# A change to a kernel

A Trainium2 kernel in raw Bass. Each change is traced through the code before it is run; then its result is given, and at the end why.

## The inputs

From the reference program:

~~~python
D_MODEL = 1024
BATCH = 1
SEQ = 256
DEPTH = 2
GRID_W = 64
CTX_LEN = 256
N_MIXERS = 4
Q_BLOCK = 128
ROPE_BASE = 10000.0
EPS = 1e-6
ADA_CHUNKS = 6
RET_HEADS = 4
RET_DK = D_MODEL // RET_HEADS
RET_DV = 2 * RET_DK
RET_CHUNK = 128
DIFF_HEADS = 8
DIFF_DH = D_MODEL // (2 * DIFF_HEADS)
DIFF_DV = 2 * DIFF_DH
NA_HEADS = 16
NA_DH = D_MODEL // NA_HEADS
NA_WIN_H = 8
NA_WIN_W = 16
MLA_HEADS = 16
MLA_Q_RANK = 256
MLA_KV_RANK = 128
MLA_NOPE = 64
MLA_ROPE = 32
MLA_V = 64
MLA_QK = MLA_NOPE + MLA_ROPE
FFN_HIDDEN = -(-8 * D_MODEL // (3 * 256)) * 256
N_MIXERS_2 = 2
D_FF = 4 * D_MODEL
CONV_WIDTH = 31
CONV_DIM = D_MODEL
MLSTM_INNER = 2 * D_MODEL
MLSTM_HEADS = 4
MLSTM_HEAD_DIM = MLSTM_INNER // MLSTM_HEADS
QKV_CONV_WIDTH = 5
CHUNK = 128
N_A = (DEPTH + 1) // 2
N_B = DEPTH // 2
ALPHA = (2 * DEPTH) ** 0.25
BETA = (8 * DEPTH) ** -0.25
LN_EPS = 1e-5
_drawn_inputs = setup_inputs
def setup_inputs(seed=0):
    out = dict(first_inputs(seed))
    for name, value in second_inputs(seed + 1).items():
        if name != "x":
            out[name + "_2"] = value
    return out
def setup_inputs(seed=0):
    import zlib
    import numpy as np
    out = dict(_drawn_inputs(seed))
    spreads = {}
    factors = {'ret_norm_g': 8.0,
     'diff_q_norm_g': 8.0,
     'diff_k_norm_g': 8.0,
     'diff_lambda': 8.0,
     'diff_subln_g': 24.052,
     'ada_b_2': 2.995,
     'conv_b_pw1_2': 8.0,
     'conv_b_dw_2': 8.0,
     'conv_ln_g_2': 35.719,
     'conv_ln_b_2': 41.824,
     'conv_b_pw2_2': 22.635,
     'ml_b_conv_2': 8.0,
     'ml_b_o_2': 26.115,
     'ml_gn_g_2': 28.546,
     'ml_skip_2': 28.586}
    for name, (base, spread) in spreads.items():
        noise = np.random.default_rng([zlib.crc32(name.encode()), seed]).standard_normal(out[name].shape)
        drawn = base * np.exp(spread * noise) if base else spread * noise
        out[name] = __import__('jax').numpy.asarray(drawn.astype(out[name].dtype))
    for name, factor in factors.items():
        out[name] = (out[name] * factor).astype(out[name].dtype)
    return out
~~~

## The kernel

This version passes the check below. Parts that the changes do not touch are left out, as marked.

~~~python
import math
from contextlib import ExitStack
import numpy as np
import concourse.bass as bass
from concourse import mybir
P = 128
D = 1024
LAT = 256
CTX = 256
TOK = LAT + CTX
DC = D // P
GRID_W = 64
RET_HEADS, RET_DK, RET_DV = 4, 256, 512
DIFF_HEADS, DIFF_DH, DIFF_DV = 8, 64, 128
FFN = 2816
# ... lines 16 to 22 stand in the diff
CONV_PITCH = GRID_W + 2 * CONV_PAD
CONV_ALL = (LAT + CTX) // GRID_W
CONV_IN = CONV_ALL * CONV_PITCH
CONV_RING = 3
ML_INNER, ML_HEADS, ML_DH, ML_TAPS = 2048, 4, 512, 5
MLC = ML_INNER // P
ML_IN = LAT + CTX + 2 * (ML_TAPS - 1)
ML_OUT = ML_IN - (ML_TAPS - 1)
# ... lines 31 to 35 left out
PHASES = [("ret_qk", 16), ("ret_v", 16), ("ret_g", 16), ("ret_out", 16), ("ffn0_in", 44), ("ffn0_out", 22),
          ("diff_q", 8), ("diff_k", 8), ("diff_v", 8), ("diff_out", 8), ("ffn1_in", 44), ("ffn1_out", 22),
          ("pw1", 16), ("pw2", 8),
# ... lines 39 to 47 left out
COUNT = dict(PHASES)
# ... lines 49 to 79 left out
SHARED = {"conv_w_hi_done": ("decay_exp", RET_HEADS),
# ... lines 81 to 133 left out
          "sel_in": ("decay_in", 32),
          "mask_in": ("vecs_in", 32),
          "xcl_back": ("diff_tab_in", 32),
          "x_back": ("x_first", 16),
# ... lines 138 to 143 stand in the diff
for _name, _count in VEC_LAYOUT:
    VEC[_name] = _n
    _n += _count
N_VEC = _n
def program(nc, weights, ada, c_rows_d, x_t, ctx2_t, vecs_d, consts_d, ret_rope_d, ret_decay_d, diff_tab_d, lam_d,
# ... lines 149 to 154 left out
    MUL, ADD, SUB, MAX, MIN = ALU.mult, ALU.add, ALU.subtract, ALU.max, ALU.min
    ctx = ExitStack()
    with ctx:
# ... lines 158 to 165 left out
        H_AT, ARENA, TMP_AT, CONST_AT = 64 * K, 96 * K, 192 * K, 202 * K
        HHI = at("h_hi", [P, DC, TOK], H_AT, F32R)
        HLO = at("h_lo", [P, DC, TOK], H_AT + 16 * K, F32R)
        TMP = at("tmp", [P, 2560], TMP_AT)
        IDENT = at("ident", [P, P], CONST_AT)
        ONES = at("ones", [P, P], CONST_AT + 512)
        MOD = at("mod", [P, 4 * 2 * ADA_TILES], CONST_AT + 1024)
        VECS = at("vecs", [P, N_VEC], CONST_AT + 1024 + 1536)
        FUSE_AT = CONST_AT + 1024 + 1536 + 4 * ((N_VEC + 7) // 8 * 8)
        FUSE = at("fuse", [P, 6 * DC], FUSE_AT)
        CELL = at("cell", [P, 2], FUSE_AT + 6 * DC * 4)
# ... lines 177 to 196 left out
        RSTAT = at("ret_stat", [P, 64], H_AT + 30 * K)
# ... lines 198 to 219 left out
        DCOL = at("diff_col", [P, 256], ARENA + 88 * K)
# ... lines 221 to 238 left out
        CLO = at("conv_in_lo", [P, CONV_RING, CONV_IN], ARENA + 18 * K, F32R)
        CZ = at("conv_z", [P, 8, TOK], ARENA + 32 * K)
        CACC = at("conv_acc", [P, 4, TOK], ARENA + 48 * K)
        WDHI = at("conv_w_hi", [P, 8 * CONV_W], ARENA + 92 * K, F32R)
# ... lines 243 to 248 stand in the diff
        MLO = at("mlp_lo", [P, MLP_HALF_C, TOK], ARENA + 32 * K, F32R)
        MHI1 = at("mlp1_hi", [P, 2 * MLP_HALF_C, LAT], ARENA, F32R)
        MLO1 = at("mlp1_lo", [P, 2 * MLP_HALF_C, LAT], ARENA + 32 * K, F32R)
        ZD = at("z_down", [P, 2, 2, 512], ARENA + 64 * K)
# ... lines 253 to 289 left out
        GT = X[0:32, 5:7, LAT:TOK]
# ... lines 291 to 303 left out
        M_PAD, M_ACC = TMP[:, 0:ML_IN], TMP[:, 520:520 + ML_OUT]
# ... lines 305 to 321 left out
        PS = [ctx.enter_context(nc.psum_tensor(f"bank{i}", [P, 512], F32)) for i in range(8)]
        sems = {}
        def S(name):
            held = SHARED[name][0] if name in SHARED else name
            if held not in sems:
                sems[held] = ctx.enter_context(nc.semaphore(held))
            return sems[held]
        def N(name, n):
            return (SHARED[name][1] if name in SHARED else 0) + n
        raw_full = [S(f"raw_full{s}") for s in range(SLOTS)]
        ada_full = [S(f"ada_full{s}") for s in range(2)]
        def vec(name, c=0, n=1):
            return VECS[:, VEC[name] + c:VEC[name] + c + n]
# ... lines 335 to 341 left out
        def tmp(i, n=512):
            return TMP[:, 512 * i:512 * i + n]
# ... lines 344 to 358 left out
        def bank_ready(eng, ph, o, group=0):
# ... lines 360 to 362 left out
            else:
                eng.wait_ge(S("tile_done"), FIRST[ph] + COUNT[ph] // groups * (group + 1))
        class Chain:
            def __init__(self, eng, sem):
                self.eng, self.sem, self.at = eng, sem, 0
            def __call__(self, ins):
                self.at = self.at + 1
                ins.then_inc(self.sem, 1)
# ... lines 371 to 377 left out
        def _(sp):
# ... lines 379 to 443 left out
            def next_rows():
                sp.wait_ge(S("ret_y_lo_done"), 16)
# ... lines 446 to 582 left out
        def _(pe):
            mm = nc.tensor.matmul
# ... lines 585 to 606 left out
            def half_cols(ph, hi, lo, ready, ready_base, bank_left, j, tail, steps):
                g0, n = FIRST[ph], COUNT[ph]
                for k in range(n - tail):
                    slot = (g0 + k) % SLOTS
                    pe.wait_ge(S("w_lo_done"), g0 + k + 1)
                    pe.wait_ge(S(ready), ready_base + k + 1)
                    for o in range(DC):
                        if k == 0 and bank_left is not None:
                            bank_left(o)
                        last = split_mm(PS[o][:, :], w(slot, o * P, P), (hi[:, k, :], lo[:, k, :]), k == 0,
                                        k == n - tail - 1)
                        if k == n - tail - 1 and o < DC - 1:
                            last.then_inc(S("bank_done"), 1)
                    last.then_inc(S("tile_done"), 1)
                pe.wait_ge(S("w_lo_done"), g0 + n)
                pe.wait_ge(S(ready), ready_base + n)
                def end_chunk(st, c):
                    cols = STREAMS[st][1]
                    for k in range(n - tail, n):
                        last = split_mm(PS[4 * st + c // 2][:, STREAMS[c % 2][1]], w((g0 + k) % SLOTS, c * P, P),
                                        (hi[:, k, cols], lo[:, k, cols]), k == n - tail, k == n - 1)
                    return last
                for c in range(DC):
                    pe.wait_ge(S("x_part"), N("x_part", DC * j + c // 2 + 1))
                    end_chunk(0, c).then_inc(S("lat_bank"), 1)
                for c in range(DC):
                    pe.wait_ge(S("x_part"), N("x_part", DC * j + 4 + c // 2 + 1))
                    last = end_chunk(1, c)
                    if c < DC - 1:
                        last.then_inc(S("ctx_bank"), 1)
                    else:
                        last.then_inc(S("tile_done"), tail)
                    steps(c)
# ... lines 640 to 658 left out
            def ln_steps(i, j, xbase):
                if i == 1:
                    pe.wait_ge(S("lat_upd"), N("lat_upd", DC * (j + 1)))
                    for c in range(DC):
                        last = mm(PS[0][:, L_COLS], ONES[:, :], X[:, c, L_COLS], start=c == 0, stop=c == DC - 1)
                    last.then_inc(S("lat_sum"), 1)
                elif i >= 3:
                    lat_square_sum(i - 3, 1, j)
                if i == DC - 1:
                    for n in range(DC - 3, DC):
                        lat_square_sum(n, 1, j)
                    for c in range(DC):
                        pe.wait_ge(S("x_upd"), xbase + c + 1)
                        last = mm(PS[3][:, L_COLS], ONES[:, :], X[:, c, C_COLS], start=c == 0, stop=c == DC - 1)
                    last.then_inc(S("ln_sum_done"), 1)
# ... lines 674 to 752 left out
            def square_sums(q, T, bank):
                for c in range(DC):
                    square_sum(q, T, bank, c)
# ... lines 756 to 816 left out
            def ret_turn(h, t):
# ... lines 818 to 825 left out
                last.then_inc(S("on_t_done"), 1)
# ... lines 827 to 939 left out
            def do_turn(i):
# ... lines 941 to 945 left out
                for h in heads:
                    pe.wait_ge(S("d_scaled"), h + 1)
# ... lines 948 to 982 left out
            pe.wait_ge(S("std_done"), 4)
# ... lines 984 to 993 left out
            def pw1_tile(t):
# ... lines 995 to 997 left out
                for k in range(DC):
                    last = split_mm(PS[pw1_bank(t)][:, :], w((FIRST["pw1"] + t) % SLOTS, k * P, P),
                                    (HHI[:, k, :], HLO[:, k, :]), k == 0, k == DC - 1)
                last.then_inc(S("tile_done"), 1)
            def conv_taps(p):
                pe.wait_ge(S("conv_diag_done"), p + 1)
                pe.wait_ge(S("cin_lo_done"), N("cin_lo_done", p + 1))
                if p >= 2:
                    pe.wait_ge(S("conv_z_done"), p - 1)
                out = PS[conv_bank(p)][:, :].rearrange("p (r w) -> p r w", w=GRID_W)
                for j in range(PE_TAPS[p]):
                    first = CONV_W - PE_TAPS[p] + j
                    last = split_mm(out, (CDHI[:, p % 2, j, :], CDLO[:, p % 2, j, :]),
# ... lines 1011 to 1021 stand in the diff
                pe.wait_ge(S("h_lo_done"), 4 * DC + k + 1)
                for s in range(LOOKAHEAD):
                    last = split_mm(PS[pw1_bank(s)][:, :], w((FIRST["pw1"] + s) % SLOTS, k * P, P),
                                    (HHI[:, k, :], HLO[:, k, :]), k == 0, k == DC - 1)
                    if k == DC - 1:
                        last.then_inc(S("tile_done"), 1)
            for t in range(LOOKAHEAD, 16):
                pw1_tile(t)
                if t == LOOKAHEAD:
# ... lines 1031 to 1045 stand in the diff
                tok = slice(t * P, (t + 1) * P)
                for kk in range(2):
                    k = 2 * s + kk
                    last = split_mm(PS[2 * t + half][:, :], (hi[:, k, tok], lo[:, k, tok]),
                                    w(slot, 512 * kk, 512), k == 0, stop and kk == 1)
# ... lines 1051 to 1158 left out
            def gate_product(n, f, bank, hi, lo, first, last):
                a = LAT + 32 * (f % 8)
                both, high = (XR[:, GATE_ROWS[n][f // 8], a:a + m] for m in (32, 16))
                if last:
                    mm(PS[bank][0:16, :], high, lo, start=False, stop=False)
                    ins = mm(PS[bank][0:32, :], both, hi, start=False, stop=True)
                else:
                    mm(PS[bank][0:32, :], both, hi, start=first, stop=False)
                    ins = mm(PS[bank][0:16, :], high, lo, start=False, stop=False)
                ins.then_inc(S("gate_mm"), 1)
# ... lines 1169 to 1380 left out
        def _(act):
            def f(out, in_, func, **kw):
                return nc.scalar.activation(out, in_, func, **kw)
# ... lines 1384 to 1392 left out
            def weights_only(ph, less=0):
                tiles(act, COUNT[ph] - less, SLOTS, lambda t, i, s: hi_ahead(ph, t, s))
# ... lines 1395 to 1399 left out
            def squares(q, T, z, ready, ready_base, bank=0):
                f(CELL[:, 1:2], ONES[:, 0:1], ACT.Sqrt)
                for c in range(DC):
                    act.wait_ge(S(ready), ready_base + c + 1)
                    if c >= 2:
                        act.wait_ge(S("sq_used"), q * DC + c - 1)
                    f(tmp(3 + c % 2, T), z[:, c, 0:T], ACT.Square).then_inc(S("sq_done"), 1)
                std(q, T, bank, 1 if bank else 0)
# ... lines 1408 to 1504 left out
            f(C_ROWS[:, 2:4, :], C_ROWS[:, 2:4, :], ACT.Silu).then_inc(S("silu_c_done"), 1)
            for t in range(16):
                hi_ahead("ret_qk", t, t)
                act.wait_ge(S("qk_lat"), t + 1)
                f(QK[:, t, LAT:TOK], PS[t % 8][:, LAT:TOK], ACT.Copy).then_inc(S("qk_free"), 1)
            def rv_copies(g):
                for t in (1, 3):
                    bank_ready(act, "ret_v", t, g)
                    f(RV[:, t, 512 * g:512 * (g + 1)], PS[4 * (g % 2) + t][:, :], ACT.Copy).then_inc(S("rv_act"), 1)
# ... lines 1514 to 1520 left out
            def ret_gate(t, i, s):
                hi_ahead("ret_g", t, s)
                act.wait_ge(S("tile_done"), t + (FIRST["ret_g"] + 1))
                f(RG[:, t, :], PS[s % 8][:, :], ACT.Silu).then_inc(S("rg_free"), 1)
# ... lines 1525 to 1531 left out
            def ret_root(h, t):
                n, st = 4 * h + t, 16 * t
                act.wait_ge(S("ret_var"), n + 1)
                f(RSTAT[:, st + 9:st + 10], RSTAT[:, st + 8:st + 9], ACT.Sqrt).then_inc(S("ret_std"), 1)
            def ret_normed(h, t):
                n, st = 4 * h + t, 16 * t
                act.wait_ge(S("ret_nmr"), n + 1)
                if n >= 2:
                    act.wait_ge(S("on_t_done"), n - 1)
                f(ON[:, t % 2, :], PS[3 + t][:, :], ACT.Identity, scale=RSTAT[:, st + 10:st + 11],
                  bias=RSTAT[:, st + 11:st + 12]).then_inc(S("on_done"), 1)
            def ret_high(c):
                f(YHI[:, c, :], RG[:, c, :], ACT.Copy).then_inc(S("ret_y_hi_done"), 1)
            act.wait_ge(S("log_gamma_done"), 1)
# ... lines 1546 to 1555 left out
            act.wait_ge(S("score_done"), 3 * RET_HEADS)
# ... lines 1557 to 1574 left out
            def ffn(layer, T, q, m, x0):
# ... lines 1576 to 1582 left out
                def tile(t, i, s):
                    hi_ahead(ph, t, s)
                    p = i * 4 + s // 2
                    if s % 2 == 0:
                        act.wait_ge(S("tile_done"), t + (FIRST[ph] + 1))
                        act.wait_ge(S(f"ffn{layer}_g_free"), p + 3)
                        f(tmp(3 + s // 2 % 2, T), PS[s][:, 0:T], ACT.Silu).then_inc(S(f"ffn{layer}_a_free"), 1)
                    else:
                        act.wait_ge(S(f"ffn{layer}_g_free"), p + 5)
                        f(fhi[:, p, 0:T], tmp(s // 2 % 2, T), ACT.Copy).then_inc(S("f_hi_done"), 1)
# ... lines 1593 to 1596 left out
                shift = shifts(2, 0)
                for t in range(FFN_C):
                    hi_ahead("ffn1_out", t, t)
                    c = t - CTX2_AT
                    if 0 <= c < DC:
                        act.wait_ge(S("c4_raw"), N("c4_raw", c + 1))
                        f(HHI[:, c, C_COLS], hbuf(c)[:, C_COLS], ACT.Identity, bias=shift(c, 1)).then_inc(S("c4_hi"), 1)
            ffn(0, TOK, 1, 1, 0)
            rms_halves(2, 2, 1, 8, shifts(1, 0), lambda n: hi_ahead("diff_q", n - LOOKAHEAD, n - LOOKAHEAD))
            def d_square(g, i):
# ... lines 1607 to 1610 left out
                f(DSQ[:, n % 2, :], PS[D_BANKS[g][i]][:, :], ACT.Square).then_inc(S("dtok_sq"), 1)
            def d_roots(g, part):
                act.wait_ge(S("dtok_sum"), 4 * g + 2 * part + 2)
                cols = d_root(g, 2 * part, 2)
                f(cols, cols, ACT.Sqrt, scale=1.0 / DIFF_DH, bias=vec("eps", 0)).then_inc(S("dtok_std"), 1)
            def d_copies(g):
                for b in range(4):
                    act.wait_ge(S("dtok_turn"), 4 * g + b + 1)
                    dst = DQ[:, 2 * b:2 * b + 2, :].rearrange("p h n -> p (h n)") if g == 0 else DK[:, 4 * (g - 1) + b, :]
                    f(dst, PS[D_BANKS[g][b]][:, :], ACT.Copy).then_inc(S("dtok_copy"), 1)
            def v_copies(g):
                for i in (1, 3):
                    d_ready(act, g, i)
                    f(DV[:, i, 512 * (g - 3):512 * (g - 2)], PS[D_BANKS[g][i]][:, :], ACT.Copy).then_inc(S("v_free"), 1)
# ... lines 1625 to 1644 left out
            def d_exps(u):
                for m in range(2):
# ... lines 1647 to 1650 left out
                    f(DE[:, u % 2, m, :], PS[D_SCORE[u % 2][m]][:, :], ACT.Exp, scale=-1.0,
                      bias=DCOL[:, col:col + 1], accum_out=(D_S0, D_S1)[m][:, u:u + 1]).then_inc(S("d_exp"), 1)
            def d_pt_copy(a):
# ... lines 1654 to 1656 left out
                f(DPT[:, a % 2, :], PS[D_TURN[a % 2]][:, :], ACT.Copy).then_inc(S("d_pt"), 1)
# ... lines 1658 to 1661 left out
            def d_root_of(i, cols):
                act.wait_ge(S("d_var"), i + 1)
                f(D_VAR[:, cols], D_VAR[:, cols], ACT.Sqrt).then_inc(S("d_std"), 1)
            def do_high(i):
# ... lines 1666 to 1668 left out
                f(DOHI[:, heads[0]:heads[0] + n, :].rearrange("p h n -> p (h n)"), PS[bank][:, 0:n * LAT], ACT.Copy,
                  scale=DCOL[:, 1:2]).then_inc(S("do_hi_done"), 1)
# ... lines 1671 to 1676 left out
            for u in range(2, 17):
                if u < 16:
                    d_exps(u)
                else:
                    f(CELL[:, 1:2], ONES[:, 0:1], ACT.Sqrt)
# ... lines 1682 to 1693 left out
            weights_only("diff_out")
            f(WDHI[:, :], vec("w_dw", 0, 8 * CONV_W), ACT.Copy).then_inc(S("conv_w_hi_done"), 1)
            ffn(1, LAT, 3, 3, 16)
            h_hi(4, LAT, shifts(2, 0))
            def conv_diag(p):
                if p >= 2:
                    act.wait_ge(S("conv_pe_done"), p - 1)
                for j in range(PE_TAPS[p]):
                    tap = p * CONV_W + CONV_W - PE_TAPS[p] + j
# ... lines 1703 to 1708 stand in the diff
                hi_ahead("pw1", t, t)
                if t == 0:
                    conv_diag(0)
                if t % 2 == 0:
                    act.wait_ge(S("tile_done"), FIRST["pw1"] + t + 1)
                    if p >= 2:
# ... lines 1715 to 1720 stand in the diff
                        act.wait_ge(S("conv_pe_done"), p - CONV_RING + 1)
# ... lines 1722 to 1728 stand in the diff
                    act.wait_ge(S("cz_lo_done"), c - 1)
                own(f(tmp(c % 2), CZ[:, c, :], ACT.Silu, scale=vec("conv_ln_g", c), bias=vec("conv_ln_b", c)))
                f(HHI[:, c, :], tmp(c % 2), ACT.Copy).then_inc(S("cz_hi_done"), 1)
            weights_only("pw2", 1)
            def mlp(j, T, q, m, ln):
                if j == 0:
                    ln_halves("pw2", q, m, 2, ln, fused_shift)
                mhi = MHI if j == 0 else MHI1
                for n, (ph, ph_out, done) in enumerate(MLP_PARTS[j]):
                    before = done + 8 * (2 * j + n)
                    def tile(t, i, s):
# ... lines 1740 to 1744 left out
                        f(mhi[:, t, 0:T], tmp(3 + s % 2, T), ACT.Square).then_inc(S("m_hi_done"), 1)
                    tiles(act, COUNT[ph], 8, tile)
                    if j:
                        for t in range(COUNT[ph_out] - LOOKAHEAD):
                            hi_ahead(ph_out, t, t)
                    else:
                        weights_only(ph_out, n)
# ... lines 1752 to 1755 left out
                for t in range(2):
                    act.wait_ge(S("tok_var"), N("tok_var", t + 1))
                    f(ZCOL[:, t, 2:3], ZCOL[:, t, 1:2], ACT.Sqrt, bias=vec("eps", 1)).then_inc(S("tok_std"), 1)
            mlp(0, TOK, 5, 5, 1)
            for n in range(COUNT["up"]):
# ... lines 1761 to 1768 left out
                if kind == "x":
                    act.wait_ge(S("tile_done"), FIRST["up"] + n + 1)
                    f(XMHI[:, t, :], PS[t % 4][:, :], ACT.Copy).then_inc(S("up_hi_done"), 1)
                elif kind == "z":
                    act.wait_ge(S("tile_done"), FIRST["up"] + n + 1)
                    f(MZ[:, t, :], PS[t % 4][:, 0:LAT], ACT.Silu).then_inc(S("z_free"), 1)
# ... lines 1775 to 1790 left out
            def ml_v_copies(g):
                for t in (1, 3):
                    bank_ready(act, "ml_v", t, g)
                    f(MV[:, t, 512 * g:512 * (g + 1)], PS[4 * (g % 2) + t][:, :], ACT.Copy).then_inc(S("v_done"), 1)
            def vt_hi(c):
# ... lines 1796 to 1798 left out
                f(VHI[:, :], PS[c // 4 % 2 * 4][:, :], ACT.Copy).then_inc(S("vt_done"), 1)
# ... lines 1800 to 1818 left out
            def x_hi(k):
                act.wait_ge(S("tile_done"), FIRST["ml_o"] + 48 + k + 1)
                f(XMHI[:, k, :], XC[:, k, :], ACT.Copy).then_inc(S("xc_hi_done"), 1)
# ... lines 1822 to 1839 left out
            def k_copies(g):
# ... lines 1841 to 1847 left out
                for o in range(4):
                    bank_ready(act, "ml_k", o, g)
                    if o % 2:
                        f(MK[:, 4 * g + o, :], PS[4 * (g % 2) + o][:, :], ACT.Copy).then_inc(S("k_done"), 1)
                    f(KHI[:, o, :], PS[4 * (g % 2) + o][:, :], ACT.Copy).then_inc(S("k_hi"), 1)
# ... lines 1853 to 1857 left out
            def rb_copies(n0, n1):
                for n in range(n0, n1):
                    act.wait_ge(S("rb_mm"), n + 1)
                    f(X[:, n, LAT:TOK], PS[1 + n % 2][:, 0:LAT], ACT.Copy).then_inc(S("rb_copy"), 1)
# ... lines 1862 to 1901 left out
            def gn_root(q, heads):
                act.wait_ge(S("ret_var"), 17 + q)
                var = gn_part(GN_VAR, heads)
                f(var, var, ACT.Sqrt).then_inc(S("ret_std"), 1)
            def gn_normed(q, heads):
                act.wait_ge(S("ret_nmr"), 17 + q)
                for h in heads:
                    z = MH[:, 0, 512 * h:512 * (h + 1)]
                    f(z, z, ACT.Identity, scale=GN_RSTD[:, h:h + 1], bias=GN_NMR[:, h:h + 1]).then_inc(S("hn_done"), 1)
            gn_root(0, range(3))
            gn_normed(0, range(3))
            def copy_gate_row(n):
                act.wait_ge(S("g_rows"), N("g_rows", n + 1))
                f(gate_row(n // 2, n % 2), halves(PS[(0, 2, 1, 3)[n]][:, :]), ACT.Copy).then_inc(S("g_copied"), 1)
            def y_hi(c):
                act.wait_ge(S("ml_y_raw"), c + 1)
                f(MYHI[:, c, :], tmp(c % 4, LAT), ACT.Copy).then_inc(S("ml_y_hi"), 1)
# ... lines 1919 to 1958 left out
            for g in range(4):
                act.wait_ge(S("f1_raw"), N("f1_raw", g + 1))
                f(HHI[:, 2 * g:2 * g + 2, P:LAT], FRAW[1][:, 2 * g:2 * g + 2, :], ACT.Copy).then_inc(S("f1_hi"), 1)
            mlp(1, LAT, 7, 7, 3)
        @block.vector
        def _(dve):
# ... lines 1965 to 1970 left out
            def lo_ahead(ph, t, s):
                n0 = FIRST[ph] + LOOKAHEAD
                lo(t + n0, (n0 + s) % SLOTS)
            def ada_product(a, tile, area):
                junk, _, rows = area
                for st in range(2):
                    ins = V.scalar_tensor_tensor(junk[:, :] if st == 0 else tile, tile, 1.0, rows[:, st, :], MUL, MUL,
# ... lines 1978 to 1993 left out
            def weights_only(ph, n_ada=0, g0=0, area=None, less=0):
                def both(t, i, s):
                    lo_ahead(ph, t, s)
                    ada_tile(t, i, s, SLOTS, g0, area)
                tiles(dve, n_ada, SLOTS, both)
                tiles(dve, COUNT[ph] - less - n_ada, SLOTS, lambda t, i, s: lo_ahead(ph, t + n_ada, s + n_ada))
# ... lines 2000 to 2009 left out
            def inverse_std(q, T):
                dve.wait_ge(S("std_done"), q + 1)
# ... lines 2012 to 2041 left out
            def part_residual(ph, layer, gate, tail):
                for o in range(DC):
                    if o < DC - 1:
                        dve.wait_ge(S("bank_done"), BANKS_BEFORE[ph, 0] + o + 1)
                    else:
                        dve.wait_ge(S("tile_done"), FIRST[ph] + COUNT[ph] - tail)
# ... lines 2048 to 2058 left out
            def ctx_residual(ph, c, layer, gate, j):
                if c < DC - 2:
                    dve.wait_ge(S("ctx_bank"), N("ctx_bank", (DC - 1) * j + c // 2 * 2 + 2))
                else:
                    dve.wait_ge(S("tile_done"), FIRST[ph] + COUNT[ph])
# ... lines 2064 to 2067 left out
            def ctx_inverse(q):
                dve.wait_ge(S("std_done"), q + 1)
# ... lines 2070 to 2075 left out
            def lat_lo(c, j, shift):
                dve.wait_ge(S("lat_hi"), N("lat_hi", DC * j + c + 1))
                V.scalar_tensor_tensor(HLO[:, c, L_COLS], hbuf(c)[:, L_COLS], shift(c, 0),
                                       HHI[:, c, L_COLS].bitcast(F32), ADD, SUB).then_inc(S("lat_lo"), 1)
            def ctx_modulate(m, scale, shift, low=None):
                for c in range(DC + 1):
# ... lines 2082 to 2087 left out
                    if g >= 0:
                        dve.wait_ge(S("h_hi_done"), m * DC + g + 1)
                        V.scalar_tensor_tensor(HLO[:, g, C_COLS], hbuf(g)[:, C_COLS], shift(g, 1),
                                               HHI[:, g, C_COLS].bitcast(F32), ADD, SUB).then_inc(S("h_lo_done"), 1)
                    if low and c in (4, 7):
                        low(5 + c // 7)
            def rms_halves(ph, q, m, j, x0, layer, gate, scale, shift, low=None):
# ... lines 2095 to 2116 left out
                ctx_modulate(m, scale, shift, low)
            def ln_halves(ph, q, m, j, ln, layer, gate, scale, shift):
                part_residual(ph, layer, gate, 2)
                lo_ahead(ph, COUNT[ph] - 2, COUNT[ph] - 2)
# ... lines 2121 to 2127 left out
                own(V.tensor_scalar(tmp(2)[:, L_COLS], PS[0][:, L_COLS], 1.0 / D, None, MUL))
                for c in range(DC):
                    V.tensor_tensor(X[:, c, L_COLS], X[:, c, L_COLS], tmp(2)[:, L_COLS], SUB).then_inc(S("lat_centered"), 1)
# ... lines 2131 to 2136 left out
                lat_inverse(j)
                for c in range(5):
                    if c < 4:
                        lat_raw(c, j, scale)
# ... lines 2141 to 2147 stand in the diff
                for c in range(4, DC + 1):
                    if c < DC:
                        lat_raw(c, j, scale)
                    if c > 4:
                        lat_lo(c - 1, j, shift)
                dve.wait_ge(S("z_centered"), DC * (ln + 1))
                ctx_inverse(q)
                ctx_modulate(m, scale, shift)
            def layer_norm(ln, q, T, z, sum_bank=0):
                dve.wait_ge(S("ln_sum_done"), ln + 1)
                own(V.tensor_scalar(tmp(2, T), PS[sum_bank][:, 0:T], 1.0 / D, None, MUL))
                for c in range(DC):
                    V.tensor_tensor(z[:, c, 0:T], z[:, c, 0:T], tmp(2, T), SUB).then_inc(S("z_centered"), 1)
                dve.wait_ge(S("z_centered"), DC * (ln + 1))
                inverse_std(q, T)
            def log_sigmoid(q, x, a, e, u, l, t1, out, weights=None):
# ... lines 2164 to 2170 left out
                own(V.tensor_tensor(e, e, t1, SUB))
# ... lines 2172 to 2204 left out
            for t in range(16):
# ... lines 2206 to 2213 left out
                V.tensor_tensor(rot[64:128, :], ps[0:64, 0:LAT], ROPE[0:64, 1, par, :], MUL).then_inc(S("qk_lat"), 1)
# ... lines 2215 to 2230 left out
            dve.sem_inc(S("log_gamma_done"), 1)
# ... lines 2232 to 2247 left out
            def ret_att(h, b):
                if h:
                    dve.wait_ge(S("ret_o_done"), 4 * h)
                dve.wait_ge(S("score_done"), 3 * h + b + 1)
# ... lines 2252 to 2271 left out
            def ret_gated(h, t):
                dve.wait_ge(S("on_t_done"), 4 * h + t + 1)
                y = RG[:, 4 * h:4 * h + 4, t * P:(t + 1) * P]
                V.tensor_tensor(y, PS[ret_turn_bank(h, t)][:, :].rearrange("p (f n) -> p f n", f=4), y, MUL).then_inc(S("ret_y_done"), 1)
            def ret_lo(c):
                dve.wait_ge(S("ret_y_hi_done"), c + 1)
                V.tensor_tensor(YLO[:, c, :], RG[:, c, :], YHI[:, c, :].bitcast(F32), SUB)\
                    .then_inc(S("ret_y_lo_done"), 1)
# ... lines 2280 to 2314 left out
            def ffn(layer, T, q, m, x0):
# ... lines 2316 to 2346 left out
                else:
                    tiles(dve, COUNT[ph], 8, tile)
                    rows_back(5)
                    scale, shift = mods(2, 0)
# ... lines 2351 to 2367 left out
                    def lat_low(c):
                        dve.wait_ge(S("h_hi_done"), 4 * DC + c + 1)
                        V.scalar_tensor_tensor(HLO[:, c, L_COLS], hbuf(c)[:, L_COLS], shift(c, 0),
                                               HHI[:, c, L_COLS].bitcast(F32), ADD, SUB).then_inc(S("h_lo_done"), 1)
                    for c in range(DC):
# ... lines 2373 to 2382 left out
                        V.tensor_scalar(hbuf(c)[:, L_COLS], X[:, c, L_COLS], scale(c, 0), None, MUL).then_inc(S("raw_done"), 1)
# ... lines 2384 to 2470 left out
            def d_head_var(heads, cols):
                dve.wait_ge(S("d_ssq"), N("d_ssq", heads))
                V.scalar_tensor_tensor(D_VAR[:, cols], D_SSQ[:, cols], 1.0 / DIFF_DV, D_EPS[:, cols], MUL, ADD)\
                    .then_inc(S("d_var"), 1)
# ... lines 2475 to 2494 left out
            def do_scale(h):
                for n in (2 * h, 2 * h + 1):
                    last = V.tensor_scalar(DO[:, n, :], DO[:, n, :], D_RSTD[:, n:n + 1], None, MUL)
                last.then_inc(S("d_scaled"), 1)
            def do_lo(i):
# ... lines 2500 to 2503 left out
                V.scalar_tensor_tensor(DOLO[:, part, :].rearrange("p h n -> p (h n)"), PS[bank][:, 0:n * LAT],
                                       DCOL[:, 1:2], DOHI[:, part, :].rearrange("p h n -> p (h n)").bitcast(F32),
                                       MUL, SUB).then_inc(S("do_lo_done"), n)
# ... lines 2507 to 2528 left out
            def conv_input(p):
                ps, gate = PS[3 * (p % 2) + 1], tmp(3 + p % 2)
                rows = CIN[:, p % CONV_RING, :].rearrange("p (r w) -> p r w", w=CONV_PITCH)
                a, g = (x[:, :].rearrange("p (r w) -> p r w", w=GRID_W) for x in (ps, gate))
                edge = GRID_W - CONV_PAD
                V.scalar_tensor_tensor(rows[:, :, CONV_PAD:CONV_PAD + GRID_W], a, vec("b_pw1", p), g, ADD, MUL)
                V.scalar_tensor_tensor(rows[:, CONV_ROWS:CONV_ALL - 1, CONV_PAD + GRID_W:CONV_PITCH],
                                       a[:, CONV_ROWS + 1:CONV_ALL, 0:CONV_PAD], vec("b_pw1", p),
                                       g[:, CONV_ROWS + 1:CONV_ALL, 0:CONV_PAD], ADD, MUL)
                V.scalar_tensor_tensor(rows[:, CONV_ROWS + 1:CONV_ALL, 0:CONV_PAD],
                                       a[:, CONV_ROWS:CONV_ALL - 1, edge:GRID_W], vec("b_pw1", p),
                                       g[:, CONV_ROWS:CONV_ALL - 1, edge:GRID_W], ADD, MUL)\
                    .then_inc(S("pw1_a_free"), 1)
                dve.wait_ge(S("pw1_a_free"), p + 1)
            def conv_lo(p):
                dve.wait_ge(S("cin_hi_done"), N("cin_hi_done", p + 1))
                V.tensor_tensor(CLO[:, p % CONV_RING, :], CIN[:, p % CONV_RING, :],
                                CHI[:, p % CONV_RING, :].bitcast(F32), SUB).then_inc(S("cin_lo_done"), 1)
            for t in range(16):
                lo_ahead("pw1", t, t)
                if t % 2 == 0:
                    continue
                p = t // 2
# ... lines 2552 to 2563 stand in the diff
                        ins = V.scalar_tensor_tensor(acc, x_j, w_j, acc, MUL, ADD)
                    own.at += 1
                    ins.then_inc(S("dve_own"), 1)
                    if j:
# ... lines 2568 to 2582 stand in the diff
                        .then_inc(S("cz_lo_done"), 1)
            def norm_gains(g, b, j, layer, first):
                a = layer * 2 * ADA_TILES
                sc, sh = (MOD[:, a + 2 * DC * k:a + 2 * DC * (k + 1)] for k in (first + 1, first))
                gain, bias = vec(g, 8 * j, DC), vec(b, 8 * j, DC)
                f_gain, f_bias = FUSE[:, 0:2 * DC], FUSE[:, 2 * DC:4 * DC]
                a_gain, a_bias = FUSE[:, 4 * DC:5 * DC], FUSE[:, 5 * DC:6 * DC]
                for st in range(2):
                    V.tensor_tensor(f_gain[:, st::2], sc[:, st::2], gain, MUL)
                    V.tensor_tensor(f_bias[:, st::2], sc[:, st::2], bias, MUL)
                V.tensor_scalar(a_gain, gain, ALPHA, None, MUL)
# ... lines 2594 to 2606 stand in the diff
                own(V.tensor_tensor(z, z, rest, ADD))
            def tok_stats(z, t, half):
                own(V.bn_stats(ZSTAT[:, t, 6 * half:6 * half + 6], z[:, t, half, :]))
            def turned(t, half):
# ... lines 2611 to 2613 left out
            def tok_centered(t, half):
                z = ZTOK[:, t, half, :]
                V.scalar_tensor_tensor(z, z, ZCOL[:, t, 0:1], LNROWS[:, 2, 512 * half:512 * half + 512], SUB, MUL)
# ... lines 2617 to 2620 left out
            def tok_rstd(t):
                dve.wait_ge(S("tok_std"), N("tok_std", t + 1))
                own(V.reciprocal(ZCOL[:, t, 3:4], ZCOL[:, t, 2:3]))
# ... lines 2624 to 2650 left out
            def down_features():
                gain, bias = FUSE[:, 0:2 * DC], FUSE[:, 2 * DC:4 * DC]
# ... lines 2653 to 2765 left out
            dve.wait_ge(S("tile_done"), FIRST["up"] + COUNT["up"])
# ... lines 2767 to 2774 left out
            def gate_add(n, mms, bank):
                dve.wait_ge(S("gate_mm"), mms)
                part = PS[bank][0:32, :].rearrange("p (a n) -> p a n", a=2)
                if n == 0:
                    ins = V.tensor_scalar(GT, part, vec("b_gate")[0:32, :], None, ADD)
                else:
                    ins = V.tensor_tensor(GT, part, GT, ADD)
                ins.then_inc(S("gate_acc"), 1)
                dve.wait_ge(S("gate_acc"), n + 1)
            def conv_chunk(k):
# ... lines 2785 to 2790 left out
                for j in range(ML_TAPS):
                    x_j, w_j = M_PAD[:, j:j + ML_OUT], vec("ml_w_conv", k * ML_TAPS + j)
# ... lines 2793 to 2796 left out
                    else:
                        V.scalar_tensor_tensor(M_ACC, x_j, w_j, M_ACC, MUL, ADD).then_inc(S("mconv_done"), 1)
# ... lines 2799 to 3195 left out
~~~

## The check

Each version is built for the chip and then run in the instruction-level simulator with its race detector on. The run must end, and the outputs must be finite and agree with the reference within bounds. A version can fail by a data race, a semaphore race, a deadlock, NaN or inf, wrong values, a read of memory that it has not written, or a refusal by the build. The simulator fills memory that was never written with NaN and refuses most reads of bytes that still belong to an earlier tile.

## Change 1, to the kernel above

~~~diff
--- before.py
+++ after.py
@@ -16,7 +16,8 @@
 FFN_C = FFN // P
 MLP_HALF_C = 16
 CONV_W, CONV_ROWS = 31, LAT // GRID_W
-PE_TAPS = [12] * 7 + [16]
+PE_TAPS = [12] * 7 + [14]
+SHIFT_FROM = 2
 PE_TAPS_MAX = max(PE_TAPS)
 CONV_ZERO = 1
 CONV_PAD = CONV_W // 2
@@ -138,6 +139,15 @@
           "rows_read": ("lam_dot", 1),
           "rv_act": ("c_rows_in", 16),
           "rv_dve": ("c_rows2_in", 16),
+          "conv_shift": ("qk_lat", 16),
+          "conv_shifted": ("on_t_done", 16),
+          "conv_var": ("ret_y_hi_done", 16),
+          "mean_diag": ("ret_y_lo_done", 16),
+          "rstd4_done": ("log_gamma_done", 1),
+          "root_diag": ("score_done", 12),
+          "mean_rows": ("d_scaled", 8),
+          "root_rows": ("d_var", 2),
+          "root_copied": ("ffn0_a_free", 26),
           "q_done_act": ("lam_exp", 1)}
 VEC = {}
 _n = 0
@@ -243,6 +253,7 @@
         WDLO = at("conv_w_lo", [P, 8 * CONV_W], ARENA + 93 * K)
         CDHI = at("conv_diag_hi", [P, 2, PE_TAPS_MAX, P], ARENA + 56 * K, F32R)
         CDLO = at("conv_diag_lo", [P, 2, PE_TAPS_MAX, P], ARENA + 72 * K, F32R)
+        C_MEAN, C_SQ, C_VAR, C_STD, C_RSTD = (FUSE[:, 8 + 4 * i:12 + 4 * i] for i in range(5))
         def conv_rows(T, p, first, n=GRID_W):
             return T[:, p % CONV_RING, :].rearrange("p (r w) -> p r w", w=CONV_PITCH)[:, :, first:first + n]
         MHI = at("mlp_hi", [P, MLP_HALF_C, TOK], ARENA, F32R)
@@ -1011,11 +1022,35 @@
                                     (conv_rows(CHI, p, first), conv_rows(CLO, p, first)),
                                     j == 0, j == PE_TAPS[p] - 1)
                 last.then_inc(S("conv_pe_done"), 1)
-            def conv_feature_sum(c):
-                pe.wait_ge(S("conv_z_done"), c + 1)
-                last = mm(PS[6][:, :], ONES[:, :], CZ[:, c, :], start=c == 0, stop=c == DC - 1)
-                if c == DC - 1:
-                    last.then_inc(S("ln_sum_done"), 1)
+            def conv_shift():
+                pe.wait_ge(S("conv_z_done"), 1)
+                mm(PS[7][:, :], ONES[:, :], CZ[:, 0, :], start=True, stop=True).then_inc(S("conv_shift"), 1)
+            def conv_sums(c):
+                if c < SHIFT_FROM:
+                    pe.wait_ge(S("conv_shifted"), N("conv_shifted", c + 1))
+                else:
+                    pe.wait_ge(S("conv_z_done"), c + 1)
+                for b in range(4):
+                    mm(PS[6][:, b:b + 1], CZ[:, c, b * P:(b + 1) * P], ONES[:, 0:1], start=c == 0 and b == 0, stop=False)
+                pe.wait_ge(S("sq_done"), 4 * DC + c + 1)
+                for b in range(4):
+                    last = mm(PS[6][:, 4 + b:5 + b], tmp(c % 2)[:, b * P:(b + 1) * P], ONES[:, 0:1], start=False,
+                              stop=c == DC - 1 and b == 3)
+                last.then_inc(S("sq_used"), 1)
+            def conv_spread():
+                pe.wait_ge(S("mean_diag"), N("mean_diag", 1))
+                for b in range(4):
+                    last = mm(PS[7][:, b * P:(b + 1) * P], ONES[:, :], tmp(1)[:, b * P:(b + 1) * P], start=True, stop=True)
+                last.then_inc(S("mean_rows"), 1)
+                for b in range(4):
+                    pe.wait_ge(S("root_diag"), N("root_diag", b + 1))
+                    last = mm(PS[5][:, b * P:(b + 1) * P], ONES[:, :], tmp(0)[:, b * P:(b + 1) * P], start=True, stop=True)
+                last.then_inc(S("root_rows"), 1)
+            def spread_left(o):
+                if o == 5:
+                    pe.wait_ge(S("root_copied"), N("root_copied", 1))
+                if o == 7:
+                    pe.wait_ge(S("z_centered"), DC)
             for s in range(LOOKAHEAD):
                 pe.wait_ge(S("w_lo_done"), FIRST["pw1"] + s + 1)
             for k in range(DC):
@@ -1031,15 +1066,16 @@
                     conv_taps(0)
                 if t % 2 == 0:
                     conv_taps(t // 2 - 1)
-                    if t >= 6:
-                        conv_feature_sum(t // 2 - 3)
-            conv_feature_sum(DC - 3)
+                    if t == 4:
+                        conv_shift()
+                    for c in {8: (0, 1), 10: (2,), 12: (3,), 14: (4,)}.get(t, ()):
+                        conv_sums(c)
+            conv_sums(5)
+            conv_sums(6)
             conv_taps(DC - 1)
-            for c in range(DC - 2, DC):
-                conv_feature_sum(c)
-            square_sums(4, TOK, 7)
-            pe.wait_ge(S("std_done"), 5)
-            half_cols("pw2", HHI, HLO, "cz_lo_done", 0, None, 2, 2, lambda i: ln_steps(i, 2, 32))
+            conv_sums(DC - 1)
+            conv_spread()
+            half_cols("pw2", HHI, HLO, "cz_lo_done", 0, spread_left, 2, 2, lambda i: ln_steps(i, 2, 32))
             def tok_block(ph, hi, lo, half, s, t, stop):
                 n_half = COUNT[ph] // 2
                 slot = (FIRST[ph] + n_half * half + s) % SLOTS
@@ -1703,6 +1739,14 @@
                     f(CDHI[:, p % 2, j, :], IDENT[:, :], ACT.Copy, scale=vec("w_dw", tap))
                     last = f(CDLO[:, p % 2, j, :], IDENT[:, :], ACT.Copy, scale=WDLO[:, tap:tap + 1])
                 last.then_inc(S("conv_diag_done"), 1)
+            def conv_square(c):
+                if c < SHIFT_FROM:
+                    act.wait_ge(S("conv_shifted"), N("conv_shifted", c + 1))
+                else:
+                    act.wait_ge(S("conv_z_done"), c + 1)
+                if c >= 2:
+                    act.wait_ge(S("sq_used"), 4 * DC + c - 1)
+                f(tmp(c % 2), CZ[:, c, :], ACT.Square).then_inc(S("sq_done"), 1)
             act.wait_ge(S("conv_w_lo_done"), N("conv_w_lo_done", 1))
             for t in range(16):
                 p = t // 2
@@ -1715,6 +1759,8 @@
                         act.wait_ge(S("pw1_a_free"), p - 1)
                     f(tmp(3 + p % 2), PS[3 * (p % 2)][:, :], ACT.Sigmoid, bias=vec("b_pw1", 8 + p))\
                         .then_inc(S("pw1_gate_free"), 1)
+                    for c in {8: (0, 1), 10: (2,), 12: (3,), 14: (4, 5)}.get(t, ()):
+                        conv_square(c)
                 else:
                     act.wait_ge(S("pw1_a_free"), p + 1)
                     if p >= CONV_RING:
@@ -1722,7 +1768,16 @@
                     f(CHI[:, p % CONV_RING, :], CIN[:, p % CONV_RING, :], ACT.Copy).then_inc(S("cin_hi_done"), 1)
                     if p + 1 < DC:
                         conv_diag(p + 1)
-            squares(4, TOK, CZ, "z_centered", 0, 7)
+            conv_square(DC - 2)
+            f(CELL[:, 1:2], ONES[:, 0:1], ACT.Sqrt)
+            conv_square(DC - 1)
+            act.wait_ge(S("conv_var"), N("conv_var", 1))
+            f(C_STD, C_VAR, ACT.Sqrt, bias=vec("eps", 1)).then_inc(S("std_done"), 1)
+            act.wait_ge(S("rstd4_done"), N("rstd4_done", 1))
+            for b in range(4):
+                f(tmp(0)[:, b * P:(b + 1) * P], IDENT[:, :], ACT.Copy, scale=C_RSTD[:, b:b + 1])\
+                    .then_inc(S("root_diag"), 1)
+            f(CELL[:, 1:2], ONES[:, 0:1], ACT.Silu)
             for c in range(DC):
                 act.wait_ge(S("cz_norm"), c + 1)
                 if c >= 2:
@@ -2141,7 +2196,7 @@
                     if c:
                         lat_lo(c - 1, j, shift)
                 dve.wait_ge(S("x_upd"), 8 * (ln + 4) + (0 if ln == 1 else 8))
-                dve.wait_ge(S("ln_sum_done"), ln + 1)
+                dve.wait_ge(S("ln_sum_done"), ln)
                 own(V.tensor_scalar(tmp(2)[:, C_COLS], PS[3][:, L_COLS], 1.0 / D, None, MUL))
                 for c in range(DC):
                     V.tensor_tensor(X[:, c, C_COLS], X[:, c, C_COLS], tmp(2)[:, C_COLS], SUB).then_inc(S("z_centered"), 1)
@@ -2552,12 +2607,18 @@
                 dve.wait_ge(S("tile_done"), FIRST["pw1"] + t + 1)
                 dve.wait_ge(S("pw1_gate_free"), p + 1)
                 conv_input(p)
+                if p == SHIFT_FROM:
+                    dve.wait_ge(S("conv_shift"), N("conv_shift", 1))
+                    own(V.tensor_scalar(tmp(2), PS[7][:, :], 1.0 / P, None, MUL))
+                shift = tmp(2).rearrange("p (r w) -> p r w", w=GRID_W)
                 acc0, acc1 = CACC[:, 2 * (p % 2), :], CACC[:, 2 * (p % 2) + 1, :]
                 for j in range(CONV_W - PE_TAPS[p]):
                     acc = (acc0, acc1)[j % 2].rearrange("p (r w) -> p r w", w=GRID_W)
                     x_j, w_j = conv_rows(CIN, p, j), vec("w_dw", p * CONV_W + j)
                     if j == 0:
                         ins = V.tensor_scalar(acc, x_j, w_j, vec("b_dw", p), MUL, ADD)
+                    elif j == 1 and p >= SHIFT_FROM:
+                        ins = V.scalar_tensor_tensor(acc, x_j, w_j, shift, MUL, SUB)
                     elif j == 1:
                         ins = V.tensor_scalar(acc, x_j, w_j, None, MUL)
                     else:
@@ -2568,15 +2629,38 @@
                         dve.wait_ge(S("dve_own"), own.at - 1)
                     if j == 1:
                         conv_lo(p)
+                    if j == 2 and p == SHIFT_FROM + 1:
+                        for c in range(SHIFT_FROM):
+                            V.tensor_tensor(CZ[:, c, :], CZ[:, c, :], tmp(2), SUB).then_inc(S("conv_shifted"), 1)
                 dve.wait_ge(S("dve_own"), own.at)
                 own(V.tensor_tensor(acc0, acc0, acc1, ADD))
                 dve.wait_ge(S("conv_pe_done"), p + 1)
                 V.tensor_tensor(CZ[:, p, :], acc0, PS[3 * (p % 2) + 2][:, :], ADD).then_inc(S("conv_z_done"), 1)
-            dve.wait_ge(S("conv_z_done"), 8)
-            layer_norm(0, 4, TOK, CZ, 6)
+            dve.wait_ge(S("sq_used"), 5 * DC)
+            own(V.tensor_scalar(C_MEAN, PS[6][:, 0:4], 1.0 / D, None, MUL))
+            own(V.tensor_tensor(C_SQ, C_MEAN, C_MEAN, MUL))
+            V.scalar_tensor_tensor(C_VAR, PS[6][:, 4:8], 1.0 / D, C_SQ, MUL, SUB).then_inc(S("conv_var"), 1)
+            for b in range(4):
+                last = V.tensor_scalar(tmp(1)[:, b * P:(b + 1) * P], IDENT[:, :], C_MEAN[:, b:b + 1], None, MUL)
+            last.then_inc(S("mean_diag"), 1)
+            dve.wait_ge(S("std_done"), 5)
+            V.reciprocal(C_RSTD, C_STD).then_inc(S("rstd4_done"), 1)
+            dve.wait_ge(S("mean_rows"), N("mean_rows", 1))
+            def conv_center(c):
+                V.tensor_tensor(CZ[:, c, :], CZ[:, c, :], PS[7][:, :], SUB).then_inc(S("z_centered"), 1)
+            conv_center(0)
+            conv_center(1)
+            dve.wait_ge(S("root_rows"), N("root_rows", 1))
             for c in range(DC + 2):
                 if c < DC:
-                    V.tensor_tensor(CZ[:, c, :], CZ[:, c, :], tmp(2), MUL).then_inc(S("cz_norm"), 1)
+                    dve.wait_ge(S("z_centered"), c + 1)
+                    V.tensor_tensor(CZ[:, c, :], CZ[:, c, :], tmp(2) if c else PS[5][:, :], MUL)\
+                        .then_inc(S("cz_norm"), 1)
+                    if c == 0:
+                        V.tensor_copy(tmp(2), PS[5][:, :]).then_inc(S("root_copied"), 1)
+                        dve.wait_ge(S("root_copied"), N("root_copied", 1))
+                if c + 2 < DC:
+                    conv_center(c + 2)
                 if c >= 2:
                     dve.wait_ge(S("cz_hi_done"), c - 1)
                     V.tensor_tensor(HLO[:, c - 2, :], tmp(c % 2), HHI[:, c - 2, :].bitcast(F32), SUB)\
@@ -2594,13 +2678,16 @@
                 own(V.tensor_scalar(a_bias, bias, ALPHA, None, MUL))
                 own(V.tensor_tensor(f_bias, f_bias, sh, ADD))
             for c in range(DC):
+                if c % 3 == 0:
+                    lo_ahead("pw2", c // 3, c // 3)
                 for st, cols in STREAMS:
                     g = mod(2, 2, c, st)
                     own(V.tensor_tensor(FUSE[:, 0:1], vec("b_pw2", c), g, MUL))
                     last = V.tensor_scalar(X[:, c, cols], X[:, c, cols], ALPHA, FUSE[:, 0:1], MUL, ADD)
                     own(last)
             norm_gains("ln1_g", "ln1_b", 0, 2, 3)
-            weights_only("pw2", less=2)
+            for t in range(3, COUNT["pw2"] - 2):
+                lo_ahead("pw2", t, t)
             def tok_sum(z, g, t, half, rest):
                 z = z[:, t, half, :]
                 own(V.tensor_tensor(halves(z), halves(PS[2 * t + half][:, :]), gate_row(g, half), MUL))
~~~

### Trace

1. The diff, in order.
 - `PE_TAPS` ends in 14, not 16; `SHIFT_FROM = 2`.
 - Nine `SHARED` names ride on old semaphores.
 - `C_MEAN` to `C_RSTD` take `FUSE` columns 8 to 27.
 - PE: `conv_shift` (bank 7), `conv_sums` (bank 6), `conv_spread` (banks 7 and 5) and `spread_left`; the old feature and square sums and the `std_done` 5 wait go.
 - ACT: `conv_square` into `tmp(0)`/`tmp(1)`, the root, and the diagonals in `tmp(0)`.
 - DVE: `ln_halves` waits for `ln`; the shift goes to `tmp(2)`; statistics, centring and scaling are new; `lo_ahead("pw2", ...)` moves.

2. Taps. For p = 7, PE takes taps 17 to 30 and DVE runs `range(31 - 14)`, taps 0 to 16, so each tap occurs once. `CDHI` is 2·14·128·4 = 14336 bytes, within the 16 KiB between offsets 56K and 72K.

3. Can the shared bases be wrong? `conv_shift` waits for 17 on `qk_lat`, which has 16 increments in `range(16)`. `on_t_done` is waited to 4·3+3+1 = 16, `ret_y_hi_done` and `ret_y_lo_done` count 16 chunks, `score_done` is waited to 3·4 = 12, `d_scaled` counts 8 heads, and `log_gamma_done` has one `sem_inc`. `ffn0_a_free` at 26 disagrees with 22 tiles. The sibling wait `g_free >= p + 3`, where two buffers need p-1, points to four earlier increments, and 22 + 4 = 26 fits. The lines that add those four, and the number of `d_var` groups, are left out. Old increments belong to finished phases that the conv phase consumes.

4. Shift, first trips. PE at t = 4 runs `pw1_tile(4)`, `conv_taps(1)`, then `conv_shift()`, which waits for `conv_z_done` 1. DVE p = 0 supplies it from `conv_pe_done` 1. DVE at p = 2 (t = 5) waits for 17 before reading bank 7; PE issues the shift before `pw1_tile(5)`, so there is no cycle. From p = 2, accumulator 1 starts as `x*w - shift`. Blocks 0 and 1 are subtracted at p = 3, j = 2. Could PE still be reading `CZ[:, 0]` then? The conv_shift increment was awaited at p = 2. All 8 blocks lose the same per-token value, which LayerNorm cancels. `CZ[:, 1]`, from p = 1, lies before many `dve_own` waits on later instructions of the in-order Vector queue.

5. Does interleaving squares with gates deadlock?
 - ACT t = 8: squares 0 and 1 need `conv_shifted` 17 and 18, from DVE p = 3, which needs `cin_hi` 4 from ACT t = 7, already done.
 - PE t = 8: `conv_taps(3)`, then sums 0 and 1 wait for `sq_done` 33 and 34.
 - ACT t = 10: square 2 needs `conv_z_done` 3 (taps 2, PE t = 6) and `sq_used` 33 (sum 0).
 - ACT t = 12: square 3 needs z 4 and `sq_used` 34.
 - ACT t = 14: square 5 needs z 6 (taps 5, PE t = 12, before sum 3) and `sq_used` 36 (sum 3). Sum 3 needs square 3, done at ACT t = 12.
 - PE t = 14: taps 6 need `cin_lo` 7, from DVE p = 6, which needs `cin_hi` 7 from ACT t = 13. Sum 4 needs square 4.
 - After the loop, sums 5 and 6 follow `pw1_tile(15)`, so ACT t = 15 is fed. Square 6 needs `sq_used` 37 and z 7. Square 7 needs z 8, after taps 7, and `sq_used` 38. No cycle.

6. Does bank 6 accumulate correctly? Only c = 0, b = 0 has `start`. The Trainium skill's PSUM page states that this clears the whole bank's bits, so columns 1 to 7 first overwrite and then add. Per group, `out[token, 0]` is the sum over 128 features; eight c's give the sum over D = 1024. Columns 4 to 7 gather squares. DVE reads after `sq_used` 5·8 = 40, the last sum. No write and read of the bank overlap.

7. Statistics. `C_MEAN` and `C_SQ` are each followed by the `own` chain, whose wait stands in left-out lines. `C_VAR` signals `conv_var`; ACT takes the root with eps; `std_done` 5 leads to `reciprocal`, then `rstd4_done` 2. Every `C_` column is written before its read. Could `norm_gains` overwrite `C_RSTD` early? It writes columns 16 to 31, but DVE has passed `root_rows`, which PE signals only after all four ACT diagonals. That closes it.

8. Spread. DVE writes `tmp(1)` after `sq_used` 40, so PE has finished the squares; ACT writes `tmp(0)` later still. `ONES` times a diagonal puts mean[n] or rstd[n] on every partition. Four `start=True` products in one bank clear bits, not data, and no block accumulates further. DVE centres from bank 7 while PE fills bank 5, a different bank; it reads bank 5 only after `root_rows`. ACT reuses `tmp(0)` after `cz_norm` 1, hence after PE's reads.

9. Does `pw2` write a bank still read, now that the `std_done` wait is gone? It starts on `cz_lo_done` 1. By then gate banks 0 and 3, value banks 1 and 4, conv bank 2 and sums bank 6 have all been consumed earlier on DVE. Bank 5 waits for `root_copied` 27, which follows both of its readers in order. Bank 7 waits for `z_centered` 8. The last centring is at loop c = 5, needing `cz_hi_done` up to 4 and nothing of `pw2`. No cycle, no collision.

10. DVE tail. c = 0 multiplies from bank 5, copies to `tmp(2)` and waits; c = 1 to 7 use `tmp(2)`. Each multiplication waits for `z_centered` c + 1, and centring c + 2 runs ahead. Totals stay at 8.

11. Counts. Conv no longer adds to `ln_sum_done`, so `ln_halves` with ln = 1 needs 1, given by `ln_steps`. `layer_norm` still waits `ln + 1`; its only printed call is removed. `sq_done`, `sq_used`, `std_done` and `z_centered` keep their former totals.

12. Moved weights. c = 0, 3, 6 issue tiles 0, 1, 2, then `range(3, 6)` gives 3, 4, 5: six, as `less=2` gave. Tile 6 stays in `ln_halves`. ACT splits them after its Silu loop, which DVE has already fed.

13. Variance as E[z²] - mean² loses digits only when the mean dominates; the shift removes a common offset first, and all products are fp32. The riskiest access is `pw2` into banks 5 and 7, closed by `spread_left`. The residual risk lies in unseen shared counts, `d_var` and `ffn0_a_free`. The forecast is that the version passes.

Verdict before the run: it passes the check (chance of passing: 82 in 100).

### Result

The version passed the check. It also gave the right result on a Trainium2 chip.

## Why change 1 passed

A near version failed with a data race:

~~~text
PsumBankConflict: PSUM bank conflict (core 0): DVE READ(bank5) and the earlier Activation READ(bank5) both use PSUM bank 5, partitions 0-31, and nothing orders them: the earlier instruction is Activation instruction #901 and engine DVE is only synchronized with Activation instructions through #899.
Prior Instruction I-18997 : ACT Activation wait:S[d_var]>=3 out=[dt.float32@tmp_55_set+1024:[[2560, 128], [1, 512]]] in=[dt.float32@bank5_set:[[512, 128], [1, 512]], 0, 1, 0] func=ActivationFunctionType.Copy  update:S[ffn0_a_free]++1
[cut]
~~~

From that version to this one:

~~~diff
--- before.py
+++ after.py
@@ -1779,6 +1779,4 @@
                     .then_inc(S("root_diag"), 1)
             f(CELL[:, 1:2], ONES[:, 0:1], ACT.Silu)
-            act.wait_ge(S("root_rows"), N("root_rows", 1))
-            f(tmp(2), PS[5][:, :], ACT.Copy).then_inc(S("root_copied"), 1)
             for c in range(DC):
                 act.wait_ge(S("cz_norm"), c + 1)
@@ -2657,8 +2655,9 @@
                 if c < DC:
                     dve.wait_ge(S("z_centered"), c + 1)
-                    if c == 1:
-                        dve.wait_ge(S("root_copied"), N("root_copied", 1))
                     V.tensor_tensor(CZ[:, c, :], CZ[:, c, :], tmp(2) if c else PS[5][:, :], MUL)\
                         .then_inc(S("cz_norm"), 1)
+                    if c == 0:
+                        V.tensor_copy(tmp(2), PS[5][:, :]).then_inc(S("root_copied"), 1)
+                        dve.wait_ge(S("root_copied"), N("root_copied", 1))
                 if c + 2 < DC:
                     conv_center(c + 2)
~~~

The easiest place to break was bank 5, which holds the inverse deviation spread by `conv_spread` and must be read twice: once to scale block 0 and once to fill `tmp(2)`.

In the near version both engines waited for `root_rows`. ACT then ran `f(tmp(2), PS[5][:, :], ACT.Copy)` while DVE multiplied `CZ[:, 0, :]` by `PS[5][:, :]`. DVE waited for `root_copied` only at `c == 1`, so nothing ordered the two reads. The message names ACT's copy, with its `wait:S[d_var]>=3` (base 2 plus 1) and `ffn0_a_free` increment. Its printed part gives no DVE instruction; the partner is likely the `c == 0` multiply.

The rule comes from the message and the Trainium skill's PSUM page, which agree: two engines on one bank and quadrant collide even when both only read. The page measured ScalarE-read with VectorE-read raising the error on 20 of 20 executes, so the near version would likely be harmed on a chip (not run).

The cure is `V.tensor_copy(tmp(2), PS[5][:, :])`: both reads now sit on DVE's queue. The following `root_copied` wait orders `tmp(2)` before `c == 1`, and `spread_left(5)` keeps `pw2` out until the copy ends. This version's pass in the simulator and on a chip agrees.

The trace in hindsight. Steps 8 to 10 decided it: bank 5 is read after `root_rows`, both reads stand in the DVE tail, and `pw2` waits for the copy. No step asked whether another engine reads bank 5 at the same time, the near version's actual fault.

Step 9 is false in "needing `cz_hi_done` up to 4": in iteration c = 5 `conv_center(7)` precedes the wait for 4, so the last centring needs only 3. It is also false that gate banks 0 and 3 were consumed on DVE: ACT's Sigmoid reads `PS[3 * (p % 2)]`, and DVE only waits for `pw1_gate_free` before `conv_input`, which is what orders those reads before `pw2`.

Step 3 guessed the extra four increments behind 26 on `ffn0_a_free` and left `d_var` open; the message's `d_var>=3` confirms the waited value, and the pass settles that both bases work here. Step 7 relied on the left-out body of `own`.

To carry over. When a PSUM result gains a second consumer, check which engine issues each read of that bank: a ScalarE read and a VectorE read of one bank and quadrant need an order between them even though neither writes.
